# A change to a kernel

A Trainium2 kernel in Tile. Each change is traced through the code before it is run; then its result is given, and at the end why.

## The inputs

From the reference program:

~~~python
D_MODEL = 1024
BATCH = 1
SEQ = 512
DEPTH = 2
CHUNK = 64
N_MEM = 256
D_MIX = D_MODEL
D_A = D_MIX // 2
D_B = D_MIX - D_A
HGRN_KDIM = 128
HGRN_HEADS = D_A // HGRN_KDIM
HGRN_VDIM = D_A // HGRN_HEADS
POOL_WINDOWS = (2, 4, 8, 16)
POOL_GROUPS = len(POOL_WINDOWS)
POOL_CH = D_B // POOL_GROUPS
D_IN = 4 * D_A + D_B
D_FF = ((8 * D_MODEL // 3) + 127) // 128 * 128
XA_HEADS = 4
XA_HEAD_DIM = D_MODEL // XA_HEADS
EPS = 1e-6
kernel_name = 'hymba_hgrn2_pool_macaron_memxattn'
_drawn_inputs = setup_inputs
def setup_inputs(seed: int = 0) -> dict:
    key = jax.random.key(seed)
    ks = jax.random.split(key, 24)
    f32 = jnp.float32
    def nrm(k, shape, scale):
        return jax.random.normal(k, shape, f32) * scale
    def gain(k, shape):
        return 1.0 + 0.1 * jax.random.normal(k, shape, f32)
    L, D, F = DEPTH, D_MODEL, D_FF
    return {
        'x': nrm(ks[0], (BATCH, SEQ, D), 1.0),
        'mem': nrm(ks[1], (BATCH, N_MEM, D), 1.0),
        'ffn1_norm': gain(ks[2], (L, D)),
        'ffn1_w1': nrm(ks[3], (L, D, F), D ** -0.5),
        'ffn1_w3': nrm(ks[4], (L, D, F), D ** -0.5),
        'ffn1_w2': nrm(ks[5], (L, F, D), F ** -0.5),
        'mix_norm': gain(ks[6], (L, D)),
        'w_in': nrm(ks[7], (L, D, D_IN), D ** -0.5),
        'lb_logits': nrm(ks[8], (L, D_A), 1.0),
        'hgrn_norm': gain(ks[9], (L, D_A)),
        'pool_w': nrm(ks[10], (L, POOL_GROUPS, POOL_CH, POOL_CH), POOL_CH ** -0.5),
        'pool_scale': gain(ks[11], (L, D_B)),
        'w_out': nrm(ks[12], (L, D_MIX, D), D_MIX ** -0.5),
        'xa_norm': gain(ks[13], (L, D)),
        'mem_norm': gain(ks[14], (L, D)),
        'xa_wq': nrm(ks[15], (L, D, D), D ** -0.5),
        'xa_wkv': nrm(ks[16], (L, D, 2 * D), D ** -0.5),
        'xa_wo': nrm(ks[17], (L, D, D), D ** -0.5),
        'ffn2_norm': gain(ks[18], (L, D)),
        'ffn2_w1': nrm(ks[19], (L, D, F), D ** -0.5),
        'ffn2_w3': nrm(ks[20], (L, D, F), D ** -0.5),
        'ffn2_w2': nrm(ks[21], (L, F, D), F ** -0.5),
        'final_norm': gain(ks[22], (D,)),
    }
def setup_inputs(seed=0):
    import zlib
    import numpy as np
    out = dict(_drawn_inputs(seed))
    spreads = {}
    factors = {'xa_norm': 4.622, 'mem_norm': 3.164}
    for name, (base, spread) in spreads.items():
        noise = np.random.default_rng([zlib.crc32(name.encode()), seed]).standard_normal(out[name].shape)
        drawn = base * np.exp(spread * noise) if base else spread * noise
        out[name] = __import__('jax').numpy.asarray(drawn.astype(out[name].dtype))
    for name, factor in factors.items():
        out[name] = (out[name] * factor).astype(out[name].dtype)
    return out
~~~

## The kernel

This version passes the check below. Parts that the changes do not touch are left out, as marked.

~~~python
from contextlib import ExitStack
import concourse.bass as bass
import concourse.tile as tile
from concourse import mybir
from concourse.masks import make_identity
from concourse._compat import with_exitstack
F32 = mybir.dt.float32
F32R = mybir.dt.float32r
I32 = mybir.dt.int32
AF = mybir.ActivationFunctionType
ALU = mybir.AluOpType
AX = mybir.AxisListType
P = 128
D = 1024
T = 512
M = 256
L = 2
NK = D // P
NT = T // P
DA = 512
H = 4
FF = 2816
NJ = FF // P
# ... lines 24 to 30 stand in the diff
    nc = tc.nc
    pe, act, dve, pool = nc.tensor, nc.scalar, nc.vector, nc.gpsimd
    const = ctx.enter_context(tc.tile_pool(name="const", bufs=1))
    wp = ctx.enter_context(tc.tile_pool(name="wp", bufs=3))
    hp = ctx.enter_context(tc.tile_pool(name="hp", bufs=16))
    sp = ctx.enter_context(tc.tile_pool(name="sp", bufs=19))
    tp = ctx.enter_context(tc.tile_pool(name="tp", bufs=2))
    sm = ctx.enter_context(tc.tile_pool(name="sm", bufs=3))
    pacc = ctx.enter_context(tc.tile_pool(name="pacc", bufs=4, space=bass.MemoryType.PSUM))
    pp = ctx.enter_context(tc.tile_pool(name="pp", bufs=4, space=bass.MemoryType.PSUM))
    def acc_tile():
# ... lines 42 to 149 stand in the diff
        mss = sm.tile([P, 2], F32, tag="mss", name="mss", bufs=1)
        for i in range(2):
            t = s_tile([P, D], F32, "mraw")
            nc.scalar.dma_start(t, ap["mem"][0, i * P:(i + 1) * P, :])
            junk = s_tile([P, D], F32, "mjunk")
            act.activation(junk, t, AF.Square, accum_out=mss[:, i:i + 1])
            mr.append(t)
        mrs = sm.tile([P, 2], F32, tag="mrs", name="mrs", bufs=1)
        dve.tensor_scalar(mss, mss, 1.0 / D, EPS, op0=ALU.mult, op1=ALU.add)
# ... lines 159 to 164 stand in the diff
                for i in range(2):
# ... lines 166 to 182 stand in the diff
                self.sq = s
            else:
# ... lines 185 to 220 stand in the diff
                for c, e in todo:
                    a = (whl[0][:, e, c * P:(c + 1) * P], whl[1][:, e, c * P:(c + 1) * P])
                    mm3(accs[c], a, parts[g[e]], start=gi == 0 and e == 0, stop=last and e == n - 1)
# ... lines 224 to 279 stand in the diff
        def levels():
            tot = f
            for m in (1, 2, 4, 8, 16, 32, 64, 128, 256):
                nb = T // (2 * m)
                tots = [None, None]
                for g in range(2):
                    if m == 1:
                        for hh in range(2):
                            ps = ps_tile()
                            for i in range(NT):
                                sl = slice(i * P, (i + 1) * P)
                                pe.matmul(ps[:, sl], kg[g][:, hh, sl], q[g][:, hh, sl], start=True, stop=True)
                            dve.tensor_tensor(atd[g][:, hh], ps.rearrange("p (i t) -> p i t", t=P),
                                              ident.rearrange("p (o t) -> p o t", o=1).broadcast_to([P, NT, P]), op=ALU.mult)
                            yield
                    if m <= 32:
                        ps = ps_tile()
                        for hh in range(2):
                            for i in range(NT):
                                sl = slice(i * P, (i + 1) * P)
                                rhs = qf[g][:, hh, sl].rearrange("p (b e j) -> p b e j", e=2, j=m)[:, :, 1, :]
                                o = ps[:, (hh * NT + i) * 64:(hh * NT + i + 1) * 64]
                                pe.matmul(o, kg[g][:, hh, sl], rhs, start=True, stop=True)
                        for hh in range(2):
                            o = atd[g][:, hh].rearrange("p i (b e j) -> p i b e j", e=2, j=m)
                            src = ps[:, hh * 256:(hh + 1) * 256].rearrange("p (i b j) -> p i b j", i=NT, j=m)
# ... lines 306 to 312 stand in the diff
                            for i in range(NT):
                                a = kg[g][:, hh, i * P:i * P + 64]
                                b = qf[g][:, hh, i * P + 64:(i + 1) * P]
# ... lines 316 to 322 stand in the diff
                            off[2 * g + hh] = s_tile([P, 768], F32, "off")
                            for e in range(2):
                                a = kg[g][:, hh, 2 * e * P:(2 * e + 1) * P]
                                b = qf[g][:, hh, (2 * e + 1) * P:(2 * e + 2) * P]
                                pe.matmul(ps[:, (hh * 2 + e) * P:(hh * 2 + e + 1) * P], a, b, start=True, stop=True)
# ... lines 328 to 334 stand in the diff
                            for e in range(2):
# ... lines 336 to 342 stand in the diff
                        qv = qf[g].rearrange("p h (b e j) -> p h b e j", e=2, j=m)
                        for hh in range(2):
                            dve.tensor_tensor(kv[:, hh, :, 0, :], kv[:, hh, :, 0, :],
                                              tv[:, hh, :, 1:2].broadcast_to([P, nb, m]), op=ALU.mult)
                            dve.tensor_tensor(qv[:, hh, :, 1, :], qv[:, hh, :, 1, :],
                                              tv[:, hh, :, 0:1].broadcast_to([P, nb, m]), op=ALU.mult)
# ... lines 349 to 354 stand in the diff
            for _ in range(n):
                next(lev, None)
        step(2)
# ... lines 358 to 364 stand in the diff
            act.activation(t3, t1, AF.Sigmoid)
            pool.tensor_tensor(sg[h // 2][:, h % 2], t1, t3, op=ALU.mult)
# ... lines 367 to 375 stand in the diff
                    sl = slice(i * P, (i + 1) * P)
                    mm3(accs[i], (norm.h[k][0][:, sl], norm.h[k][1][:, sl]), (wh[:, e], wl[:, e]),
                        start=k == 0, stop=k == NK - 1)
            step(2)
# ... lines 380 to 389 stand in the diff
            for t in (u, sa, sb):
                pool.memset(t[:, :16], 0.0)
            dve.tensor_tensor(u[:, 16:], ps, r, op=ALU.mult)
            src, dst, w_ = u, sa, 1
            while w_ < win:
# ... lines 395 to 415 stand in the diff
            col = [0, 384, 640]
            for i in range(NT):
                if i < 3:
# ... lines 419 to 448 stand in the diff
            t = s_tile([P, 2, 2, M], F32R, "mn")
            for e in range(2):
                k = 2 * k2 + e
                split(t[:, 0, e], t[:, 1, e], memT[:, k], scale=vcol("mem_norm", l, k))
                mn.append((t[:, 0, e], t[:, 1, e]))
# ... lines 454 to 468 stand in the diff
        sr = sm.tile([P, NT], F32, tag="sr", name="sr", bufs=2)
        dve.tensor_scalar(sr, norm.col, XSCALE, None, op0=ALU.mult)
        pr = []
        for i in range(NT):
            sl = slice(i * P, (i + 1) * P)
            pi = s_tile([P, XH, M], F32, "p")
            mx = sm.tile([P, XH], F32, tag="mx", name="mx")
            su = sm.tile([P, XH], F32, tag="su", name="su")
            for hp_ in range(2):
                ps = ps_tile()
                for hh in range(2):
                    h = 2 * hp_ + hh
                    for c in range(2):
                        x = qT[2 * h + c]
                        mm3(ps[:, hh * M:(hh + 1) * M], (x[0][:, sl], x[1][:, sl]), kT[2 * h + c], start=c == 0, stop=c == 1)
                dve.reduce_max(mx[:, 2 * hp_:2 * hp_ + 2], ps.rearrange("p (h m) -> p h m", m=M), axis=AX.X)
                nb_ = mx[:, 2 * hp_:2 * hp_ + 2]
                dve.tensor_scalar(nb_, nb_, sr[:, i:i + 1], -1.0, op0=ALU.mult, op1=ALU.mult)
                for hh in range(2):
                    h = 2 * hp_ + hh
                    act.activation(pi[:, h], ps[:, hh * M:(hh + 1) * M], AF.Exp, bias=mx[:, h:h + 1], scale=sr[:, i:i + 1],
                                   accum_out=su[:, h:h + 1])
            dve.reciprocal(su, su)
            for h in range(XH):
                dve.tensor_scalar(pi[:, h], pi[:, h], su[:, h:h + 1], None, op0=ALU.mult)
            pr.append(pi)
# ... lines 495 to 557 stand in the diff
_OUTS = [((1, 512, 1024), 'float32')]
def kernel(**inputs):
    import numpy as _np
    import concourse.bacc as _bacc
    import concourse.tile as _tile
    from concourse import mybir as _mybir
    from concourse.bass_utils import run_bass_kernel_spmd as _run
    nc = _bacc.Bacc("TRN2", target_bir_lowering=False, num_devices=1)
    arrays, args = {}, {}
    for name in _INS:
        a = _np.ascontiguousarray(inputs[name])
        arrays[f"in_{name}_dram"] = a
        args[name] = nc.dram_tensor(f"in_{name}_dram", a.shape, _mybir.dt.from_np(a.dtype), kind="ExternalInput").ap()
    outs = []
    for i, (shape, dtype) in enumerate(_OUTS):
        dt = _mybir.dt.from_np(_np.dtype(dtype))
        outs.append(nc.dram_tensor(f"out_{i}_dram", shape, dt, kind="ExternalOutput").ap())
# ... lines 575 to 578 left out
~~~

## The check

Each version is built for the chip and then run in the instruction-level simulator with its race detector on. The run must end, and the outputs must be finite and agree with the reference within bounds. A version can fail by a data race, a semaphore race, a deadlock, NaN or inf, wrong values, a read of memory that it has not written, or a refusal by the build. The simulator fills memory that was never written with NaN and refuses most reads of bytes that still belong to an earlier tile. Tile gives a tile its slot at its first write; tiles of one tag take their slots in the order in which the code first writes them, while other ready work may be reordered; a deadlock over slots is found when the kernel is built.

## Change 1, to the kernel above

~~~diff
--- before.py
+++ after.py
@@ -24,7 +24,7 @@
 EPS = 1e-6
 XH = 4
 XSCALE = 256.0 ** -0.5
-VECS = [("ffn1_norm", 8), ("mix_norm", 8), ("xa_norm", 8), ("mem_norm", 8), ("ffn2_norm", 8),
+VECS = [("mix_norm", 8), ("xa_norm", 8), ("mem_norm", 8), ("ffn2_norm", 8),
         ("hgrn_norm", 4), ("pool_scale", 4), ("lb_logits", 4)]
 @with_exitstack
 def trunk_kernel(ctx: ExitStack, tc: tile.TileContext, ap: dict, out: bass.AP):
@@ -42,108 +42,164 @@
         return pacc.tile([P, 512], F32, tag="acc", name="acc")
     def ps_tile():
         return pp.tile([P, 512], F32, tag="ps", name="ps")
-    def h_tile(dt=F32R):
-        return hp.tile([P, 512], dt, tag="h", name="h")
+    def h_tile():
+        return hp.tile([P, 512], F32R, tag="h", name="h")
     def s_tile(shape, dt, name):
         return sp.tile(shape, dt, tag="s", name=name)
-    def split(hi, lo, src, scale=None, src2=None):
+    def split(hi, lo, src, scale=None):
         if scale is None:
             act.copy(hi, src)
             dve.tensor_tensor(lo, src, hi.bitcast(F32), op=ALU.subtract)
         else:
             act.activation(hi, src, AF.Copy, scale=scale)
             dve.scalar_tensor_tensor(lo, src, scale, hi.bitcast(F32), op0=ALU.mult, op1=ALU.subtract)
-    def load_w(src, shape):
-        n = 1
-        for s in shape[1:]:
-            n *= s
-        raw = wp.tile([P, 1024], F32, tag="raw", name="raw", bufs=4)
-        hi = wp.tile([P, 1024], F32R, tag="whi", name="whi")
-        lo = wp.tile([P, 1024], F32R, tag="wlo", name="wlo")
-        rv = raw[:, :n]
-        if len(shape) == 3:
-            rv = rv.rearrange("p (a b) -> p a b", b=shape[2])
-        nc.sync.dma_start(rv, src)
-        split(hi[:, :n], lo[:, :n], raw[:, :n])
-        hv, lv = hi[:, :n], lo[:, :n]
-        if len(shape) == 3:
-            hv = hv.rearrange("p (a b) -> p a b", b=shape[2])
-            lv = lv.rearrange("p (a b) -> p a b", b=shape[2])
-        return hv, lv
     def mm3(o, a, b, start, stop):
         pe.matmul(o, a[0], b[0], start=start, stop=False)
         pe.matmul(o, a[0], b[1], start=False, stop=False)
         pe.matmul(o, a[1], b[0], start=False, stop=stop)
+    class Weights:
+        RAW, HL = 4, 3
+        def __init__(self):
+            self.src, self.raw, self.hl, self.at = [], {}, {}, 0
+        def cols(self, w, c):
+            self.src.append((w.rearrange("(k p) f -> p k f", p=P)[:, :, c * P:(c + 1) * P], NK, P))
+        def rows(self, w, k, n, lo, hi):
+            self.src.append((w.rearrange("(k p) d -> p k d", p=P)[:, k:k + n, lo:hi], n, hi - lo))
+        def project(self, w, nk, order=None):
+            for half in range(2):
+                for g in groups(nk, order):
+                    self.rows(w, g[0], len(g), half * 512, (half + 1) * 512)
+        def load(self, i):
+            if i < len(self.src) and i not in self.raw:
+                src, a, b = self.src[i]
+                t = wp.tile([P, 1024], F32, tag="raw", name="raw", bufs=self.RAW)
+                nc.sync.dma_start(t[:, :a * b].rearrange("p (a b) -> p a b", b=b), src)
+                self.raw[i] = t
+        def cut(self, i):
+            if i < len(self.src) and i not in self.hl:
+                self.load(i)
+                _, a, b = self.src[i]
+                hi = wp.tile([P, 1024], F32R, tag="whi", name="whi", bufs=self.HL)
+                lo = wp.tile([P, 1024], F32R, tag="wlo", name="wlo", bufs=self.HL)
+                n = a * b
+                split(hi[:, :n], lo[:, :n], self.raw[i][:, :n])
+                self.hl[i] = tuple(t[:, :n].rearrange("p (a b) -> p a b", b=b) for t in (hi, lo))
+        def next(self):
+            i = self.at
+            self.at += 1
+            for j in range(i, i + self.HL):
+                self.cut(j)
+            for j in range(i, i + self.HL + self.RAW):
+                self.load(j)
+            return self.hl.pop(i)
+    def groups(nk, order=None):
+        order = list(order or range(nk))
+        return [order[i:i + 2] for i in range(0, nk, 2)]
+    wts = Weights()
+    MIX_OUT = [4, 5, 6, 7, 0, 1, 2, 3]
+    POOL_ORDER = [3, 2, 1, 0]
+    for l in range(L):
+        for w1, w3, w2 in (("ffn1_w1", "ffn1_w3", "ffn1_w2"), ("ffn2_w1", "ffn2_w3", "ffn2_w2")):
+            for half in range(2):
+                n = NJ // 2
+                for j in range(half * n, (half + 1) * n):
+                    wts.cols(ap[w1][l], j)
+                    wts.cols(ap[w3][l], j)
+                wts.project(ap[w2][l][half * n * P:(half + 1) * n * P, :], n)
+            if w1 == "ffn1_w1":
+                for c in (4, 5, 6, 7, 0, 1, 2, 3, 12, 13, 14, 15):
+                    wts.cols(ap["w_in"][l], c)
+                for k in range(0, NK, 2):
+                    wts.rows(ap["w_in"][l], k, 2, 2 * DA, 3 * DA)
+                for g in POOL_ORDER:
+                    wts.cols(ap["w_in"][l], 16 + g)
+                wts.project(ap["w_out"][l], NK, MIX_OUT)
+                for c in range(NK):
+                    wts.cols(ap["xa_wkv"][l], c)
+                for c in range(NK):
+                    wts.cols(ap["xa_wq"][l], c)
+                for k in range(NK):
+                    wts.rows(ap["xa_wkv"][l], k, 1, D, 2 * D)
+                wts.project(ap["xa_wo"][l], NK)
+    xT = [const.tile([P, T], F32, name=f"xT{d}") for d in range(NK)]
+    vraw1 = s_tile([16, P], F32, "vraw1")
+    nc.scalar.dma_start(vraw1, ap["ffn1_norm"].rearrange("l (r c) -> (l r) c", c=P))
+    xr = []
+    for c in range(4):
+        t = s_tile([P, NT, 256], F32, "xraw")
+        nc.sync.dma_start(t, ap["x"][0].rearrange("(i p) d -> p i d", p=P)[:, :, c * 256:(c + 1) * 256])
+        xr.append(t)
+        if c == 1:
+            wts.load(0)
+    wts.load(1)
     ident = const.tile([P, P], F32, name="ident")
     make_identity(nc, ident)
     ones = const.tile([P, P], F32, name="ones")
     pool.memset(ones, 1.0)
     nhalf = const.tile([P, 4], F32, name="nhalf")
     pool.memset(nhalf, -0.5)
-    masks = {}
-    for m in (1, 2, 4, 8, 16, 32):
-        nb = 64 // m
-        mk = const.tile([P, 64], F32, name=f"mask{m}")
-        mv = mk.rearrange("p (b i) -> p b i", i=m)
-        pool.memset(mk, 1.0)
-        pool.affine_select(out=mv, in_=mv, compare_op=ALU.is_ge, fill=0.0, base=0,
-                           pattern=[[-2 * m, nb], [0, m]], channel_multiplier=1)
-        pool.affine_select(out=mv, in_=mv, compare_op=ALU.is_ge, fill=0.0, base=m - 1,
-                           pattern=[[2 * m, nb], [0, m]], channel_multiplier=-1)
-        masks[m] = mk.bitcast(I32)
-    cnt = const.tile([P, 16], F32, name="cnt")
-    cnt_i = const.tile([P, 16], I32, name="cnt_i")
-    pool.iota(cnt_i, pattern=[[1, 16]], base=1, channel_multiplier=0)
-    dve.tensor_copy(cnt, cnt_i)
-    dve.reciprocal(cnt, cnt)
-    vraw = sm.tile([P, P], F32, tag="vraw", name="vraw", bufs=1)
-    pool.memset(vraw, 0.0)
+    vec1 = const.tile([P, 16], F32, name="vec1")
+    vps = ps_tile()
+    pe.transpose(vps[:, :16], vraw1, ident[:16, :16])
+    dve.tensor_copy(vec1, vps[:, :16])
+    vec = const.tile([P, P], F32, name="vec")
     vrow = {}
-    at = 0
-    for name, n in VECS:
-        for l in range(L):
-            vrow[name, l] = at
-            at += n
-        nc.scalar.dma_start(vraw[at - L * n:at, :], ap[name].rearrange("l (r c) -> (l r) c", c=P))
-    vrow["final_norm", 0] = at
-    nc.scalar.dma_start(vraw[at:at + 8, :], ap["final_norm"].rearrange("(r c) -> r c", c=P))
-    at += 8
-    vec = const.tile([P, P], F32, name="vec")
-    vps = ps_tile()
-    pe.transpose(vps[:, :P], vraw, ident)
-    dve.tensor_copy(vec, vps[:, :P])
     def vcol(name, l, i):
+        if name == "ffn1_norm":
+            return vec1[:, 8 * l + i:8 * l + i + 1]
         c = vrow[name, l] + i
         return vec[:, c:c + 1]
+    def turn_x(d):
+        ps = ps_tile()
+        for i in range(NT):
+            pe.transpose(ps[:, i * P:(i + 1) * P], xr[d // 2][:, i, (d % 2) * P:(d % 2 + 1) * P], ident)
+        dve.tensor_copy(xT[d], ps)
+    masks = {}
+    cnt = const.tile([P, 16], F32, name="cnt")
     lbt = const.tile([P, L, H], F32, name="lbt")
     olb = const.tile([P, L, H], F32, name="olb")
-    lg = [vec[:, vrow["lb_logits", l]:vrow["lb_logits", l] + H] for l in range(L)]
-    lmx = sm.tile([P, H], F32, tag="lmx", name="lmx", bufs=1)
-    le = sm.tile([P, L, H], F32, tag="le", name="le", bufs=1)
-    lsum = sm.tile([P, H], F32, tag="lsum", name="lsum", bufs=1)
-    dve.tensor_tensor(lmx, lg[0], lg[1], op=ALU.max)
-    for l in range(L):
-        dve.tensor_tensor(le[:, l], lg[l], lmx, op=ALU.subtract)
-    act.activation(le, le, AF.Exp)
-    dve.tensor_tensor(lsum, le[:, 0], le[:, 1], op=ALU.add)
-    dve.reciprocal(lsum, lsum)
-    for l in range(L):
-        dve.tensor_tensor(le[:, l], le[:, l], lsum, op=ALU.mult)
-    dve.tensor_tensor(lbt[:, 0], le[:, 0], le[:, 0], op=ALU.subtract)
-    dve.tensor_tensor(lsum, le[:, 0], le[:, 1], op=ALU.add)
-    dve.tensor_tensor(lbt[:, 1], lsum, le[:, 0], op=ALU.subtract)
-    dve.tensor_scalar(olb, lbt, -1.0, 1.0, op0=ALU.mult, op1=ALU.add)
-    xT = [const.tile([P, T], F32, name=f"xT{d}") for d in range(NK)]
-    xr = []
-    for i in range(NT):
-        t = s_tile([P, D], F32, "xraw")
-        nc.sync.dma_start(t, ap["x"][0, i * P:(i + 1) * P, :])
-        xr.append(t)
-    for d in range(NK):
-        ps = ps_tile()
-        for i in range(NT):
-            pe.transpose(ps[:, i * P:(i + 1) * P], xr[i][:, d * P:(d + 1) * P], ident)
-        dve.tensor_copy(xT[d], ps)
+    def constants():
+        for m in (1, 2, 4, 8, 16, 32):
+            nb = 64 // m
+            mk = const.tile([P, 64], F32, name=f"mask{m}")
+            mv = mk.rearrange("p (b i) -> p b i", i=m)
+            pool.memset(mk, 1.0)
+            pool.affine_select(out=mv, in_=mv, compare_op=ALU.is_ge, fill=0.0, base=0,
+                               pattern=[[-2 * m, nb], [0, m]], channel_multiplier=1)
+            pool.affine_select(out=mv, in_=mv, compare_op=ALU.is_ge, fill=0.0, base=m - 1,
+                               pattern=[[2 * m, nb], [0, m]], channel_multiplier=-1)
+            masks[m] = mk.bitcast(I32)
+        cnt_i = sm.tile([P, 16], I32, tag="cnt_i", name="cnt_i", bufs=1)
+        pool.iota(cnt_i, pattern=[[1, 16]], base=1, channel_multiplier=0)
+        dve.tensor_copy(cnt, cnt_i)
+        dve.reciprocal(cnt, cnt)
+        vraw = s_tile([P, P], F32, "vraw")
+        pool.memset(vraw, 0.0)
+        at = 0
+        for name, n in VECS:
+            for l in range(L):
+                vrow[name, l] = at
+                at += n
+            nc.scalar.dma_start(vraw[at - L * n:at, :], ap[name].rearrange("l (r c) -> (l r) c", c=P))
+        vps = ps_tile()
+        pe.transpose(vps[:, :P], vraw, ident)
+        dve.tensor_copy(vec, vps[:, :P])
+        lg = [vec[:, vrow["lb_logits", l]:vrow["lb_logits", l] + H] for l in range(L)]
+        lmx = sm.tile([P, H], F32, tag="lmx", name="lmx", bufs=1)
+        le = sm.tile([P, L, H], F32, tag="le", name="le", bufs=1)
+        lsum = sm.tile([P, H], F32, tag="lsum", name="lsum", bufs=1)
+        dve.tensor_tensor(lmx, lg[0], lg[1], op=ALU.max)
+        for l in range(L):
+            dve.tensor_tensor(le[:, l], lg[l], lmx, op=ALU.subtract)
+        act.activation(le, le, AF.Exp)
+        dve.tensor_tensor(lsum, le[:, 0], le[:, 1], op=ALU.add)
+        dve.reciprocal(lsum, lsum)
+        for l in range(L):
+            dve.tensor_tensor(le[:, l], le[:, l], lsum, op=ALU.mult)
+        dve.tensor_tensor(lbt[:, 0], le[:, 0], le[:, 0], op=ALU.subtract)
+        dve.tensor_tensor(lsum, le[:, 0], le[:, 1], op=ALU.add)
+        dve.tensor_tensor(lbt[:, 1], lsum, le[:, 0], op=ALU.subtract)
+        dve.tensor_scalar(olb, lbt, -1.0, 1.0, op0=ALU.mult, op1=ALU.add)
     memT = const.tile([P, NK, M], F32, name="memT")
     def prepare_mem():
         mr = []
@@ -159,6 +215,7 @@
         pool.tensor_tensor(mrs, mss, nhalf[:, :2], op=ALU.pow)
         for i in range(2):
             dve.tensor_scalar(mr[i], mr[i], mrs[:, i:i + 1], None, op0=ALU.mult)
+        yield
         for d2 in range(NK // 2):
             ps = ps_tile()
             for e in range(2):
@@ -166,17 +223,38 @@
                     d = 2 * d2 + e
                     pe.transpose(ps[:, e * M + i * P:e * M + (i + 1) * P], mr[i][:, d * P:(d + 1) * P], ident)
             dve.tensor_copy(memT[:, 2 * d2:2 * d2 + 2, :], ps.rearrange("p (a b) -> p a b", b=M))
+            if d2 % 2:
+                yield
+    def col_rsqrt(sq, inv, tag):
+        ps = acc_tile()
+        for i in range(NT):
+            pe.matmul(ps[:, i:i + 1], sq[:, i * P:(i + 1) * P], ones[:, 0:1], start=True, stop=True)
+        v = sm.tile([P, NT], F32, tag="v", name="v")
+        dve.tensor_scalar(v, ps[:, :NT], inv, EPS, op0=ALU.mult, op1=ALU.add)
+        col = sm.tile([P, NT], F32, tag=tag, name=tag)
+        pool.tensor_tensor(col, v, nhalf, op=ALU.pow)
+        return col
+    def diagonals(col):
+        dg = tp.tile([P, NT, P], F32, tag="sqa", name="dg")
+        for i in range(NT):
+            dve.tensor_scalar(dg[:, i], ident, col[:, i:i + 1], None, op0=ALU.mult)
+        return dg
+    def col_to_row(dg):
+        pr = acc_tile()
+        pe.matmul(pr, ones, dg.rearrange("p a b -> p (a b)"), start=True, stop=True)
+        return pr
     class Norm:
-        def __init__(self, gain, l, row=True, parts=True):
-            self.gain, self.l, self.row, self.parts = gain, l, row, parts
+        def __init__(self, gain, l, row=True):
+            self.gain, self.l, self.row = gain, l, row
             self.h = [None] * NK
             self.sq = None
-            self.n = 0
+            self.ticks = 0
+            self.waiting = []
+            self.r = self.col = None
         def add(self, d):
-            if self.parts:
-                hi, lo = h_tile(), h_tile()
-                split(hi, lo, xT[d], scale=vcol(self.gain, self.l, d))
-                self.h[d] = (hi, lo)
+            hi, lo = h_tile(), h_tile()
+            split(hi, lo, xT[d], scale=vcol(self.gain, self.l, d))
+            self.h[d] = (hi, lo)
             s = tp.tile([P, T], F32, tag="sq", name="sq")
             act.activation(s, xT[d], AF.Square)
             if self.sq is None:
@@ -185,36 +263,33 @@
                 a = tp.tile([P, T], F32, tag="sqa", name="sqa")
                 pool.tensor_tensor(a, self.sq, s, op=ALU.add)
                 self.sq = a
-            self.n += 1
-            if self.n == NK:
-                self.finish()
-        def finish(self):
-            ps = ps_tile()
-            for i in range(NT):
-                pe.matmul(ps[:, i:i + 1], self.sq[:, i * P:(i + 1) * P], ones[:, 0:1], start=True, stop=True)
-            v = sm.tile([P, NT], F32, tag="v", name="v")
-            dve.tensor_scalar(v, ps[:, :NT], 1.0 / D, EPS, op0=ALU.mult, op1=ALU.add)
-            self.col = sm.tile([P, NT], F32, tag="rcol", name="rcol")
-            pool.tensor_tensor(self.col, v, nhalf, op=ALU.pow)
-            if self.row:
-                dg = tp.tile([P, NT, P], F32, tag="sqa", name="dg")
-                for i in range(NT):
-                    dve.tensor_scalar(dg[:, i], ident, self.col[:, i:i + 1], None, op0=ALU.mult)
-                pr = ps_tile()
-                pe.matmul(pr, ones, dg.rearrange("p a b -> p (a b)"), start=True, stop=True)
+        def tick(self):
+            self.ticks += 1
+            if self.ticks == 2:
+                self.col = col_rsqrt(self.sq, 1.0 / D, "rcol")
+                if self.row:
+                    self.dg = diagonals(self.col)
+            if self.ticks == 3 and self.row:
+                pr = col_to_row(self.dg)
                 self.r = tp.tile([P, T], F32, tag="rrow", name="rrow")
                 act.copy(self.r, pr)
-    def project(w, nk, parts, f, after, order=None, per=2):
-        order = list(order or range(nk))
-        groups = [order[i:i + per] for i in range(0, nk, per)]
-        wv = w.rearrange("(k p) d -> p k d", p=P)
+                for fn in self.waiting:
+                    fn()
+        def then(self, fn):
+            if self.r is None:
+                self.waiting.append(fn)
+            else:
+                fn()
+    def project(nk, parts, f, after, order=None, tiles=(ps_tile, acc_tile), between=()):
+        gs = groups(nk, order)
+        between = list(between)
+        late = []
         for half in range(2):
-            accs = [acc_tile() for _ in range(4)]
-            for gi, g in enumerate(groups):
-                whl = []
+            accs = [tiles[half]() for _ in range(4)]
+            for gi, g in enumerate(gs):
+                whl = wts.next()
                 n = len(g)
-                whl = load_w(wv[:, g[0]:g[0] + n, half * 512:(half + 1) * 512], [P, n, 512])
-                last = gi == len(groups) - 1
+                last = gi == len(gs) - 1
                 todo = [(c, e) for e in range(n) for c in range(4)]
                 if last:
                     todo = [(c, e) for c in range(4) for e in range(n)]
@@ -224,56 +299,76 @@
                     if last and e == n - 1:
                         d = half * 4 + c
                         dve.scalar_tensor_tensor(xT[d], accs[c], f, xT[d], op0=ALU.mult, op1=ALU.add)
+                        if half:
+                            after(d)
+                        else:
+                            late.append(d)
+                if between:
+                    between.pop(0)()
+                if half:
+                    for d in late[:2]:
                         after(d)
-    def col_chunk(w, c):
-        return load_w(w.rearrange("(k p) f -> p k f", p=P)[:, :, c * P:(c + 1) * P], [P, NK, P])
-    def col_matmul(ps, whl, parts, n=T):
+                    late = late[2:]
+    def col_matmul(ps, parts, n=T, before=None):
+        whl = wts.next()
         for k in range(NK):
+            if before:
+                before(k)
             mm3(ps[:, :n], (whl[0][:, k, :], whl[1][:, k, :]), parts[k], start=k == 0, stop=k == NK - 1)
-    def ffn(l, w1, w3, w2, norm, after):
+    def ffn(norm, after, before=None, between=None):
+        n = NJ // 2
         for half in range(2):
             a = []
-            for jj in range(NJ // 2):
-                j = half * (NJ // 2) + jj
-                c1 = col_chunk(w1[l], j)
+            for jj in range(n):
                 p1 = ps_tile()
-                col_matmul(p1, c1, norm.h)
+                col_matmul(p1, norm.h, before=before if half == 0 and jj == 0 else None)
+                norm.tick()
                 t1 = tp.tile([P, T], F32, tag="t1", name="t1")
-                dve.tensor_tensor(t1, p1, norm.r, op=ALU.mult)
-                act.activation(t1, t1, AF.Silu)
-                c3 = col_chunk(w3[l], j)
+                def left(p1=p1, t1=t1):
+                    dve.tensor_tensor(t1, p1, norm.r, op=ALU.mult)
+                    act.activation(t1, t1, AF.Silu)
+                norm.then(left)
                 p3 = ps_tile()
-                col_matmul(p3, c3, norm.h)
+                col_matmul(p3, norm.h)
+                norm.tick()
                 t3 = tp.tile([P, T], F32, tag="t3", name="t3")
-                dve.tensor_tensor(t3, p3, norm.r, op=ALU.mult)
-                pool.tensor_tensor(t3, t1, t3, op=ALU.mult)
                 ahl = s_tile([P, 2, T], F32R, "ahl")
-                split(ahl[:, 0], ahl[:, 1], t3)
+                def right(p3=p3, t1=t1, t3=t3, ahl=ahl):
+                    dve.tensor_tensor(t3, p3, norm.r, op=ALU.mult)
+                    pool.tensor_tensor(t3, t1, t3, op=ALU.mult)
+                    split(ahl[:, 0], ahl[:, 1], t3)
+                norm.then(right)
                 a.append((ahl[:, 0], ahl[:, 1]))
-            n = NJ // 2
-            project(w2[l][half * n * P:(half + 1) * n * P, :], n, a, 0.5,
-                    after if half else (lambda d: None))
+                if between:
+                    next(between, None)
+            if half and after is None:
+                return a
+            project(n, a, 0.5, after if half else (lambda d: None))
     def mix(l, norm, after):
-        w = ap["w_in"][l]
-        r = norm.r
         f = [s_tile([P, 2, T], F32, "f") for _ in range(2)]
         kg = [s_tile([P, 2, T], F32, "kg") for _ in range(2)]
         q = [s_tile([P, 2, T], F32, "q") for _ in range(2)]
         qf = [s_tile([P, 2, T], F32, "qf") for _ in range(2)]
         atd = [s_tile([P, 2, NT, P], F32, "atd") for _ in range(2)]
+        pw = s_tile([P, 4, P], F32, "pw")
+        nc.sync.dma_start(pw, ap["pool_w"][l].rearrange("g c d -> c g d"))
         for h in range(H):
             ps = ps_tile()
-            col_matmul(ps, col_chunk(w, 4 + h), norm.h)
-            z = tp.tile([P, T], F32, tag="t1", name="z")
-            sn = tp.tile([P, T], F32, tag="t3", name="sn")
-            dve.tensor_tensor(z, ps, r, op=ALU.mult)
-            act.activation(sn, z, AF.Sigmoid, scale=-1.0)
-            act.activation(z, z, AF.Sigmoid)
-            dve.tensor_scalar(f[h // 2][:, h % 2], z, olb[:, l, h:h + 1], lbt[:, l, h:h + 1], op0=ALU.mult, op1=ALU.add)
-            dve.tensor_scalar(kg[h // 2][:, h % 2], sn, olb[:, l, h:h + 1], None, op0=ALU.mult)
+            col_matmul(ps, norm.h)
+            norm.tick()
+            def forget(h=h, ps=ps):
+                z = tp.tile([P, T], F32, tag="t1", name="z")
+                sn = tp.tile([P, T], F32, tag="t3", name="sn")
+                dve.tensor_tensor(z, ps, norm.r, op=ALU.mult)
+                act.activation(sn, z, AF.Sigmoid, scale=-1.0)
+                act.activation(z, z, AF.Sigmoid)
+                dve.tensor_scalar(f[h // 2][:, h % 2], z, olb[:, l, h:h + 1], lbt[:, l, h:h + 1], op0=ALU.mult, op1=ALU.add)
+                dve.tensor_scalar(kg[h // 2][:, h % 2], sn, olb[:, l, h:h + 1], None, op0=ALU.mult)
+            norm.then(forget)
+        r = norm.r
         for h in range(H):
             ps = ps_tile()
-            col_matmul(ps, col_chunk(w, h), norm.h)
+            col_matmul(ps, norm.h)
             dve.tensor_tensor(q[h // 2][:, h % 2], ps, r, op=ALU.mult)
             pool.tensor_tensor(qf[h // 2][:, h % 2], q[h // 2][:, h % 2], f[h // 2][:, h % 2], op=ALU.mult)
         off = [None] * H
@@ -306,7 +401,6 @@
                             mk = masks[m].rearrange("p (b j) -> p b j", j=m)
                             for i in range(NT):
                                 dve.copy_predicated(o[:, i, :, 1, :], mk, src[:, i])
-                        yield
                     elif m == 64:
                         ps = ps_tile()
                         for hh in range(2):
@@ -316,7 +410,6 @@
                                 pe.matmul(ps[0:64, (hh * NT + i) * 64:(hh * NT + i + 1) * 64], a, b, start=True, stop=True)
                         dve.tensor_copy(atd[g][0:64, :, :, 64:128].rearrange("p h i t -> p (h i) t"),
                                         ps[0:64, :].rearrange("p (x t) -> p x t", t=64))
-                        yield
                     elif m == 128:
                         ps = ps_tile()
                         for hh in range(2):
@@ -328,7 +421,6 @@
                         for hh in range(2):
                             act.copy(off[2 * g + hh][:, 0:128], ps[:, hh * 256:hh * 256 + 128])
                             act.copy(off[2 * g + hh][:, 640:768], ps[:, hh * 256 + 128:hh * 256 + 256])
-                        yield
                     else:
                         for hh in range(2):
                             ps = ps_tile()
@@ -336,7 +428,6 @@
                                 pe.matmul(ps[:, e * 256:(e + 1) * 256], kg[g][:, hh, e * P:(e + 1) * P],
                                           qf[g][:, hh, 256:512], start=True, stop=True)
                             act.copy(off[2 * g + hh][:, 128:640], ps)
-                        yield
                     if m < 256:
                         tv = tot[g].rearrange("p h (b e) -> p h b e", e=2)
                         kv = kg[g].rearrange("p h (b e j) -> p h b e j", e=2, j=m)
@@ -349,6 +440,7 @@
                         nt_ = s_tile([P, 2, nb], F32, "tot") if m == 1 else sm.tile([P, 2, nb], F32, tag=f"tot{m}", name="tot", bufs=2)
                         dve.tensor_tensor(nt_, tv[:, :, :, 0], tv[:, :, :, 1], op=ALU.mult)
                         tots[g] = nt_
+                    yield
                 tot = tots
         lev = levels()
         def step(n=1):
@@ -358,7 +450,7 @@
         sg = [s_tile([P, 2, T], F32, "sg") for _ in range(2)]
         for h in range(H):
             ps = ps_tile()
-            col_matmul(ps, col_chunk(w, 12 + h), norm.h)
+            col_matmul(ps, norm.h)
             t1 = tp.tile([P, T], F32, tag="t1", name="gz")
             t3 = tp.tile([P, T], F32, tag="t3", name="gs")
             dve.tensor_tensor(t1, ps, r, op=ALU.mult)
@@ -367,9 +459,8 @@
             step(2)
         v = [s_tile([P, 2, DA], F32, "v") for _ in range(2)]
         accs = [acc_tile() for _ in range(NT)]
-        wv = w.rearrange("(k p) f -> p k f", p=P)
         for k2 in range(NK // 2):
-            wh, wl = load_w(wv[:, 2 * k2:2 * k2 + 2, 2 * DA:3 * DA], [P, 2, DA])
+            wh, wl = wts.next()
             for e in range(2):
                 k = 2 * k2 + e
                 for i in range(NT):
@@ -380,10 +471,11 @@
         for i in range(NT):
             dve.tensor_scalar(v[i // 2][:, i % 2], accs[i], norm.col[:, i:i + 1], None, op0=ALU.mult)
         parts = [None] * NK
-        for g in range(4):
+        pts = {}
+        for g in POOL_ORDER:
             win = 2 ** (g + 1)
             ps = ps_tile()
-            col_matmul(ps, col_chunk(w, 16 + g), norm.h)
+            col_matmul(ps, norm.h)
             u = tp.tile([P, 16 + T], F32, tag="u", name="u", bufs=1)
             sa = tp.tile([P, 16 + T], F32, tag="sa", name="sa", bufs=1)
             sb = tp.tile([P, 16 + T], F32, tag="sb", name="sb", bufs=1)
@@ -395,21 +487,22 @@
                 pool.tensor_tensor(dst[:, 16:], src[:, 16:], src[:, 16 - w_:16 + T - w_], op=ALU.add)
                 src, dst = dst, (sb if dst is sa else sa)
                 w_ *= 2
-            pt = tp.tile([P, T], F32, tag="t1", name="pt")
+            pt = tp.tile([P, T], F32, tag="t1" if g % 2 else "t3", name="pt")
             dve.scalar_tensor_tensor(pt, src[:, 16:], 1.0 / win, u[:, 16:], op0=ALU.mult, op1=ALU.subtract)
             dve.tensor_tensor(pt[:, :win], src[:, 16:16 + win], cnt[:, :win], op=ALU.mult)
             dve.tensor_tensor(pt[:, :win], pt[:, :win], u[:, 16:16 + win], op=ALU.subtract)
-            pw = sm.tile([P, P], F32, tag="pw", name="pw", bufs=2)
-            nc.sync.dma_start(pw, ap["pool_w"][l, g])
-            ps2 = ps_tile()
-            pe.matmul(ps2, pw, pt, start=True, stop=True)
-            hi, lo = h_tile(), h_tile()
-            split(hi, lo, ps2, scale=vcol("pool_scale", l, g))
-            parts[4 + g] = (hi, lo)
-            step(2)
+            pts[g] = pt
+            step(1)
         for _ in lev:
             pass
-        for h in range(H):
+        def pooled(g):
+            ps = ps_tile()
+            pe.matmul(ps, pw[:, g], pts[g], start=True, stop=True)
+            hi, lo = h_tile(), h_tile()
+            split(hi, lo, ps, scale=vcol("pool_scale", l, g))
+            parts[4 + g] = (hi, lo)
+        o, sq, dg = [None] * H, [None] * H, [None] * H
+        def read(h):
             ps = ps_tile()
             d0 = atd[h // 2][:, h % 2]
             vs = [v[i // 2][:, i % 2, h * P:(h + 1) * P] for i in range(NT)]
@@ -419,30 +512,22 @@
                     n = (3 - i) * P
                     pe.matmul(ps[:, (i + 1) * P:], vs[i], off[h][:, col[i]:col[i] + n], start=i == 0, stop=False)
                 pe.matmul(ps[:, i * P:(i + 1) * P], vs[i], d0[:, i], start=False, stop=i == NT - 1)
-            sq = tp.tile([P, T], F32, tag="sq", name="osq")
-            act.activation(sq, ps, AF.Square)
-            o = tp.tile([P, T], F32, tag="t1", name="o")
-            dve.scalar_tensor_tensor(o, ps, vcol("hgrn_norm", l, h), sg[h // 2][:, h % 2], op0=ALU.mult, op1=ALU.mult)
-            ro = row_rsqrt(sq, 1.0 / P)
-            dve.tensor_tensor(o, o, ro, op=ALU.mult)
+            sq[h] = tp.tile([P, T], F32, tag="sq", name="osq")
+            act.activation(sq[h], ps, AF.Square)
+            o[h] = tp.tile([P, T], F32, tag="t1" if h % 2 else "t3", name="o")
+            dve.scalar_tensor_tensor(o[h], ps, vcol("hgrn_norm", l, h), sg[h // 2][:, h % 2], op0=ALU.mult, op1=ALU.mult)
+        def scale(h):
+            dg[h] = diagonals(col_rsqrt(sq[h], 1.0 / P, "ocol"))
+        def emit(h):
+            pr = col_to_row(dg[h])
+            dve.tensor_tensor(o[h], o[h], pr, op=ALU.mult)
             hi, lo = h_tile(), h_tile()
-            split(hi, lo, o)
+            split(hi, lo, o[h])
             parts[h] = (hi, lo)
-        project(ap["w_out"][l], NK, parts, 1.0, after, order=[4, 5, 6, 7, 0, 1, 2, 3])
-    def row_rsqrt(sq, inv):
-        ps = ps_tile()
-        for i in range(NT):
-            pe.matmul(ps[:, i:i + 1], sq[:, i * P:(i + 1) * P], ones[:, 0:1], start=True, stop=True)
-        v = sm.tile([P, NT], F32, tag="v", name="v")
-        dve.tensor_scalar(v, ps[:, :NT], inv, EPS, op0=ALU.mult, op1=ALU.add)
-        col = sm.tile([P, NT], F32, tag="ocol", name="ocol")
-        pool.tensor_tensor(col, v, nhalf, op=ALU.pow)
-        dg = tp.tile([P, NT, P], F32, tag="sqa", name="dg")
-        for i in range(NT):
-            dve.tensor_scalar(dg[:, i], ident, col[:, i:i + 1], None, op0=ALU.mult)
-        pr = ps_tile()
-        pe.matmul(pr, ones, dg.rearrange("p a b -> p (a b)"), start=True, stop=True)
-        return pr
+        pooled(3), pooled(2), read(0), pooled(1), read(1), scale(0), pooled(0), read(2), scale(1), emit(0)
+        read(3), scale(2), emit(1)
+        project(NK, parts, 1.0, after, order=MIX_OUT, tiles=(acc_tile, ps_tile),
+                between=[lambda: (scale(3), emit(2)), lambda: emit(3)])
     def xattn(l, norm, after):
         mn = []
         for k2 in range(NK // 2):
@@ -454,15 +539,17 @@
         kT = []
         for c in range(NK):
             ps = ps_tile()
-            col_matmul(ps, col_chunk(ap["xa_wkv"][l], c), mn, n=M)
+            col_matmul(ps, mn, n=M)
             if c % 2 == 0:
                 t = s_tile([P, 2, 2, M], F32R, "kT")
             split(t[:, 0, c % 2], t[:, 1, c % 2], ps[:, :M])
             kT.append((t[:, 0, c % 2], t[:, 1, c % 2]))
+            if c % 3 == 2:
+                norm.tick()
         qT = []
         for c in range(NK):
             ps = ps_tile()
-            col_matmul(ps, col_chunk(ap["xa_wq"][l], c), norm.h)
+            col_matmul(ps, norm.h)
             t = s_tile([P, 2, T], F32R, "qT")
             split(t[:, 0], t[:, 1], ps)
             qT.append((t[:, 0], t[:, 1]))
@@ -495,63 +582,108 @@
         v = [(s_tile([P, D], F32R, "vh"), s_tile([P, D], F32R, "vl")) for _ in range(2)]
         accs = [acc_tile() for _ in range(4)]
         for k in range(NK):
-            wh, wl = load_w(ap["xa_wkv"][l][k * P:(k + 1) * P, D:2 * D], [P, D])
-            for i in range(2):
-                sl = slice(i * P, (i + 1) * P)
-                for hf in range(2):
-                    cs = slice(hf * 512, (hf + 1) * 512)
-                    mm3(accs[2 * i + hf], (mn[k][0][:, sl], mn[k][1][:, sl]), (wh[:, cs], wl[:, cs]), start=k == 0, stop=k == NK - 1)
-        for i in range(2):
+            wh, wl = wts.next()
+            last = k == NK - 1
             for hf in range(2):
                 cs = slice(hf * 512, (hf + 1) * 512)
-                split(v[i][0][:, cs], v[i][1][:, cs], accs[2 * i + hf])
+                for i in range(2):
+                    sl = slice(i * P, (i + 1) * P)
+                    mm3(accs[2 * hf + i], (mn[k][0][:, sl], mn[k][1][:, sl]), (wh[:, 0, cs], wl[:, 0, cs]),
+                        start=k == 0, stop=last)
+                    if last:
+                        split(v[i][0][:, cs], v[i][1][:, cs], accs[2 * hf + i])
         parts = []
-        for h in range(XH):
-            pT = []
+        pT = {}
+        def turn(h):
+            pT[h] = []
             for mc in range(2):
                 ps = ps_tile()
                 for i in range(NT):
                     pe.transpose(ps[:, i * P:(i + 1) * P], pr[i][:, h, mc * P:(mc + 1) * P], ident)
                 t = s_tile([P, 2, T], F32R, "pT")
                 split(t[:, 0], t[:, 1], ps)
-                pT.append((t[:, 0], t[:, 1]))
+                pT[h].append((t[:, 0], t[:, 1]))
+        def read(h):
             for dc in range(2):
-                ps = ps_tile()
+                ps = acc_tile()
                 cs = slice(h * 256 + dc * P, h * 256 + (dc + 1) * P)
                 for mc in range(2):
-                    mm3(ps, (v[mc][0][:, cs], v[mc][1][:, cs]), pT[mc], start=mc == 0, stop=mc == 1)
+                    mm3(ps, (v[mc][0][:, cs], v[mc][1][:, cs]), pT[h][mc], start=mc == 0, stop=mc == 1)
                 hi, lo = h_tile(), h_tile()
                 split(hi, lo, ps)
                 parts.append((hi, lo))
-        project(ap["xa_wo"][l], NK, parts, 1.0, after)
+        turn(0), turn(1), read(0), turn(2), read(1), turn(3), read(2), read(3)
+        project(NK, parts, 1.0, after)
+    def finish(a):
+        n = len(a)
+        gain = s_tile([P, D], F32, "gain")
+        nc.scalar.dma_start(gain, ap["final_norm"].rearrange("(o d) -> o d", o=1).broadcast_to([P, D]))
+        y = [s_tile([P, D], F32, "y") for _ in range(NT)]
+        ss = sm.tile([P, NT, 2], F32, tag="fss", name="fss", bufs=1)
+        for i in range(NT):
+            for hf in range(2):
+                ps = ps_tile()
+                for c in range(4):
+                    pe.transpose(ps[:, c * P:(c + 1) * P], xT[hf * 4 + c][:, i * P:(i + 1) * P], ident)
+                act.copy(y[i][:, hf * 512:(hf + 1) * 512], ps)
+        gs = groups(n)
+        tiles = (acc_tile, ps_tile)
+        for half in range(2):
+            cs = slice(half * 512, (half + 1) * 512)
+            accs = [tiles[half]() for _ in range(NT)]
+            for gi, g in enumerate(gs):
+                whl = wts.next()
+                last = gi == len(gs) - 1
+                todo = [(i, e) for e in range(len(g)) for i in range(NT)]
+                if last:
+                    todo = [(i, e) for i in range(NT) for e in range(len(g))]
+                for i, e in todo:
+                    sl = slice(i * P, (i + 1) * P)
+                    x = a[g[e]]
+                    mm3(accs[i], (x[0][:, sl], x[1][:, sl]), (whl[0][:, e], whl[1][:, e]),
+                        start=gi == 0 and e == 0, stop=last and e == len(g) - 1)
+                    if last and e == len(g) - 1:
+                        yi = y[i][:, cs]
+                        dve.scalar_tensor_tensor(yi, accs[i], 0.5, yi, op0=ALU.mult, op1=ALU.add)
+                        sq = tp.tile([P, 512], F32, tag="sq", name="fsq")
+                        act.activation(sq, yi, AF.Square, accum_out=ss[:, i, half:half + 1])
+                        (dve if half else pool).tensor_tensor(yi, yi, gain[:, cs], op=ALU.mult)
+                        if half:
+                            v = sm.tile([P, 1], F32, tag="fv", name="fv")
+                            dve.tensor_tensor(v, ss[:, i, 0:1], ss[:, i, 1:2], op=ALU.add)
+                            dve.tensor_scalar(v, v, 1.0 / D, EPS, op0=ALU.mult, op1=ALU.add)
+                            col = sm.tile([P, 1], F32, tag="fcol", name="fcol")
+                            pool.tensor_tensor(col, v, nhalf[:, 0:1], op=ALU.pow)
+                            act.activation(y[i][:, :512], y[i][:, :512], AF.Copy, scale=col)
+                            dve.tensor_scalar(yi, yi, col, None, op0=ALU.mult)
+                            nc.sync.dma_start(out[0, sl, :], y[i])
     norm = Norm("ffn1_norm", 0)
-    for d in range(NK):
-        norm.add(d)
-    prepare_mem()
+    def enter(k):
+        for d in {0: (0, 1, 2, 3), 2: (4, 5), 4: (6, 7)}.get(k, ()):
+            turn_x(d)
+            norm.add(d)
+    def early():
+        yield
+        yield
+        constants()
+        yield
+        yield from prepare_mem()
     for l in range(L):
         nxt = Norm("mix_norm", l)
-        ffn(l, ap["ffn1_w1"], ap["ffn1_w3"], ap["ffn1_w2"], norm, nxt.add)
+        if l == 0:
+            ffn(norm, nxt.add, before=enter, between=early())
+        else:
+            ffn(norm, nxt.add)
         norm, nxt = nxt, Norm("xa_norm", l, row=False)
         mix(l, norm, nxt.add)
         norm, nxt = nxt, Norm("ffn2_norm", l)
         xattn(l, norm, nxt.add)
-        norm = nxt
-        nxt = Norm("ffn1_norm", l + 1) if l + 1 < L else Norm("final_norm", 0, row=False, parts=False)
-        ffn(l, ap["ffn2_w1"], ap["ffn2_w3"], ap["ffn2_w2"], norm, nxt.add)
-        norm = nxt
-    xg = []
-    for d in range(NK):
-        t = h_tile(F32)
-        dve.tensor_scalar(t, xT[d], vcol("final_norm", 0, d), None, op0=ALU.mult)
-        xg.append(t)
-    for i in range(NT):
-        o = s_tile([P, D], F32, "o")
-        for hf in range(2):
-            ps = ps_tile()
-            for c in range(4):
-                pe.transpose(ps[:, c * P:(c + 1) * P], xg[hf * 4 + c][:, i * P:(i + 1) * P], ident)
-            dve.tensor_scalar(o[:, hf * 512:(hf + 1) * 512], ps, norm.col[:, i:i + 1], None, op0=ALU.mult)
-        nc.sync.dma_start(out[0, i * P:(i + 1) * P, :], o)
+        if l + 1 < L:
+            norm, nxt = nxt, Norm("ffn1_norm", l + 1)
+            ffn(norm, nxt.add)
+            norm = nxt
+        else:
+            finish(ffn(nxt, None))
 _INS = ['x', 'mem', 'ffn1_norm', 'ffn1_w1', 'ffn1_w3', 'ffn1_w2', 'mix_norm', 'w_in', 'lb_logits', 'hgrn_norm', 'pool_w',
         'pool_scale', 'w_out', 'xa_norm', 'mem_norm', 'xa_wq', 'xa_wkv', 'xa_wo', 'ffn2_norm', 'ffn2_w1', 'ffn2_w3',
         'ffn2_w2', 'final_norm']
~~~

### Trace

1. Hunks, in order.
   - `VECS` loses `ffn1_norm`.
   - `load_w` becomes the `Weights` stream: tags `raw` (4), `whi` and `wlo` (3).
   - The preamble is reordered: `vraw1` and `vec1` are new, `xraw` is cut by columns, and masks, `cnt`, `vec` and `lbt` move into `constants()`.
   - `prepare_mem` becomes a generator.
   - `col_rsqrt`, `diagonals` and `col_to_row` are split out, with PSUM from tag `acc`. `Norm` gets `tick` and `then`.
   - `project` gains `tiles`, `between` and `late`.
   - `ffn` and `mix` defer evacuations. The yields in `levels` move.
   - `pw` becomes one `s` tile. Pool outputs and `o` use tags `t1` and `t3`.
   - `xattn` reorders its v evacuation and the head work. `finish` replaces the tail.

2. Does the weight stream match its consumption? The stream per layer is: ffn1 w1/w3 alternating for 11 columns, w2 by half and group, both again, then `w_in` 4–7, 0–3, 12–15, four row pairs, `POOL_ORDER`, `w_out` in `MIX_OUT`, kv columns, q columns, kv rows, wo, ffn2. `mix` calls `next` for forget, q, gate, v, pool and `project(order=MIX_OUT)`; `xattn` follows with k, q, v rows and wo. `finish` uses `groups(11)` by half, as `Weights.project` does. The order agrees.

3. Can the weight slots block? At `next()` with i=0, entries 0, 1, 2 are cut and 3..6 loaded: four raw tiles. At i=1, entry 3 is cut into the `whi`/`wlo` slots of entry 0, whose matmuls were already traced. A middle trip repeats this, and at the end `i < len(self.src)` stops it. No cycle.

4. Preamble names and bytes. `vraw1` is [16,128], its DMA fills all 16 rows, and `ident[:16, :16]` matches K=16. `vec1` column 8*l+i matches "(l r)". `turn_x(d)` reads `xr[d // 2]` at offset (d % 2)*128, which is column block d. In `enter`, k=0 makes d 0..3, k=2 makes 4, 5 and k=4 makes 6, 7; each `parts[k]` exists before its matmul. `constants()` runs at the third `next(between, None)`, jj=2 of half 0, before `vcol("mix_norm", ...)` is traced in the half-1 project. `memT` is complete at the sixth.

5. Deferred evacuation in `ffn`. Ticks 1 and 2 leave `p1` and `p3` of jj=0 in `ps`, and `p1` of jj=1 is the third. Tick 2 takes one `acc` tile, tick 3 another, then `left` and `right` run. Three of four `ps` slots are held at most, and the previous project's half 1, on `acc`, is evacuated without needing this norm. `t1` and `t3` are first written in code order. `forget` in `mix` holds three `ps` tiles too, and `r = norm.r` comes after tick 3. Closed.

6. `h` tag, 16 slots, in the w_out project. `parts` holds 16. In half 1, gi=0 ends the use of `parts[4]`, `parts[5]`, giving four slots for `after(0)`, `after(1)`; gi=1 likewise for 2 and 3. In the last group `after(6)` needs slots freed by the c=3 matmuls, which come later in code but do not depend on it, so they can go ahead. No cycle there.

7. `s` tag, 19 slots, in `mix`: `pw`, f 2, kg 2, q 2, qf 2, atd 2, tot 2, sg 1 give 14 at most before f and q end. Later pw, kg, qf, atd, sg, v and off make 15. The yields of `levels` total 22; the steps take 2+8+8+4=22. Fine.

8. `tp` tags at the end of `mix`. `pts[3]`, `pts[1]` are in `t1` and `pts[2]`, `pts[0]` in `t3`. `pooled(3), pooled(2)` come before `read(0)`, whose o is in `t3`; `pooled(1)` precedes `read(1)`. Each tag stays at two. For `osq`: read 0, read 1, scale 0, read 2, scale 1, read 3 holds two. `dg` also holds two.

9. PSUM tag `acc` at the same place. Question: who holds the four `pacc` slots while `between` runs? The pool is made with `name="pacc", bufs=4`. Before the project, scale 0, scale 1, emit 0, scale 2 and emit 1 each take one `acc` tile and release it. Then comes `tiles=(acc_tile, ps_tile)`, so half 0 executes `accs = [tiles[half]() for _ in range(4)]` with `acc_tile`.
   - gi=0, g=[4, 5]: e=0 writes accs 0, 1, 2, 3. All four `acc` slots are now taken.
   - `between.pop(0)()` then calls `scale(3), emit(2)`. `scale(3)` calls `col_rsqrt`, whose first line is `ps = acc_tile()`: a fifth live tile of a four-slot tag. `emit(2)` calls `col_to_row` with `pr = acc_tile()`: a sixth.
   - gi=1, g=[6, 7], then `emit(3)`: a further `acc` tile.
   - gi=2, g=[0, 1]: ready, since emits 0 and 1 preceded the project.
   - gi=3, g=[2, 3]: needs `parts[2]` from `emit(2)` and `parts[3]` from `emit(3)`.

10. Can any of the four be released earlier? Each `accs[c]` is read only by the `dve.scalar_tensor_tensor(xT[d], accs[c], ...)` under `if last and e == n - 1`, after gi=3's matmuls. Those need `parts[3]`, which needs `dg[3]`, made from the column that `scale(3)` computes in its `acc` tile. That tile waits for a slot held by `accs`. The circle is closed: accs release → gi=3 → emit(2), emit(3) → acc slot → accs release.

11. Could reordering escape it? First writes within a tag keep code order, and accs 0..3 are written at gi=0, before `scale(3)`. The gi=0 matmuls depend only on `pooled` outputs and weights, so nothing lets `scale(3)` overtake them. The `ps` tag being free does not help, because both helpers name `acc_tile`.

12. Remaining places. In `xattn`, the row=False norm takes its `acc` at the second tick, with none held. `read(h)` takes `acc` tiles one at a time before the project, whose half 0 is on `ps`. `finish` has 11 ahl, gain and four y: 16 of 19; `ss[:, i]` is written in both halves before the sum. The fp32 operands go to DVE, ACT and PE as before, and GpSimd touches only SBUF (the Trainium skill's PSUM page bars it from PSUM): `yi`, `gain`, `v` and `nhalf` are SBUF.

13. Weighing. The one fault found is the slot cycle on `acc` in the first layer's `mix`, present on every schedule and met while the kernel is built. No space or operand refusal shows in front of it: the SBUF changes are small and drop tiles as well as add them. The forecast is a deadlock over PSUM slots.

Verdict before the run: it deadlocks (chance of passing: 3 in 100).

### Result

The version deadlocked.

~~~text
DeadlockException: Deadlock detected!
Tile sb_11387 (needed by I-11390, InstMemset from kernel.py::483) is waiting for a slot of tag 'sb' (without tag= or offset=, a tile's tag is its name) of pool 'tp' (bufs=1); all of that tag's slots are held by sb_11324.
Tile sa_11386 (needed by I-11389, InstMemset from kernel.py::483) is waiting for a slot of tag 'sa' (without tag= or offset=, a tile's tag is its name) of pool 'tp' (bufs=1); all of that tag's slots are held by sa_11323.
Tile u_11385 (needed by I-11388, InstMemset from kernel.py::483) is waiting for a slot of tag 'u' (without tag= or offset=, a tile's tag is its name) of pool 'tp' (bufs=1); all of that tag's slots are held by u_11322.
Tile acc_3996 (needed by I-3997, InstMatmult from kernel.py::231) is waiting for a slot of tag 'acc' (without tag= or offset=, a tile's tag is its name) of pool 'pacc' (bufs=4); all of that tag's slots are held by acc_3962, acc_3963, acc_3964, acc_3965.
Tile whi_4242 (needed by I-4244, InstTensorCopy from kernel.py::51) is waiting for a slot of tag 'whi' (without tag= or offset=, a tile's tag is its name) of pool 'wp' (bufs=3); all of that tag's slots are held by whi_4017, whi_4166, whi_4212.
Tile ps_4328 (needed by I-4335, InstMatmult from kernel.py::57) is waiting for a slot of tag 'ps' (without tag= or offset=, a tile's tag is its name) of pool 'pp' (bufs=4); all of that tag's slots are held by ps_4118, ps_4119, ps_4120, ps_4121.
Tile raw_4246 (needed by I-4247, InstDMACopy from kernel.py::76) is waiting for a slot of tag 'raw' (without tag= or offset=, a tile's tag is its name) of pool 'wp' (bufs=4); all of that tag's slots are held by raw_4088, raw_4126, raw_4170, raw_4216.
If the tiles on a line above must be live at the same time, raise bufs= for their tag or give some of them another tag.
  line 707, in kernel: with _tile.TileContext(nc) as tc:
~~~

## Trying a fix

Step 9 found it: `acc_3962` to `acc_3965` are half 0's `accs`, and `acc_3996`, needed at line 231, is the `col_rsqrt` tile of `scale(3)`. Half 1 likewise holds `ps_4118` to `ps_4121`. Half 0 must leave `acc` free; swapping `tiles` does so for both helpers.

~~~diff
--- before.py
+++ after.py
@@ -527,5 +527,5 @@
         pooled(3), pooled(2), read(0), pooled(1), read(1), scale(0), pooled(0), read(2), scale(1), emit(0)
         read(3), scale(2), emit(1)
-        project(NK, parts, 1.0, after, order=MIX_OUT, tiles=(acc_tile, ps_tile),
+        project(NK, parts, 1.0, after, order=MIX_OUT, tiles=(ps_tile, acc_tile),
                 between=[lambda: (scale(3), emit(2)), lambda: emit(3)])
     def xattn(l, norm, after):
~~~

Half 0 now holds four `ps` slots, while `scale(3)`, `emit(2)` and `emit(3)` take `acc` tiles one after another and release them before half 1 asks for four. The tiles of `read` in `ps` drain without the project, and the first `acc` tile of the next norm waits only for half 1's evacuation. No space is added. The remaining risk is a fault later in the program that the deadlock hid, such as in `finish`. Chance of passing: 87 in 100.

The patched version passed the check.

The run confirms that the swap cures the slot cycle, though not on a chip. Its price is that half 0 now shares `ps` with the `read` tiles, so its four accumulators have all their slots only after those tiles have drained. "Half 0 must leave `acc` free" is too strong: taking the helpers off `acc` would also break the cycle. "waits only for half 1's evacuation" holds for the slot; the matmul also needs `self.sq`. No other call of `project` passes `between`.

## Why change 1 failed

The section on the check gives the deciding rule: tiles of one tag are first written in code order. With `bufs=4`, a helper whose result the last group needs cannot take a fifth `acc` tile behind four live accumulators.

Before the change, `row_rsqrt` took its tiles from `ps`, and each head was finished before `project` took its accumulators, so nothing inside the loop asked for a further `acc` tile.

On a chip. The build stops while the instructions are being ordered, so no program exists and nothing reaches a chip.

The trace in hindsight. The forecast was right, by the real cause. Step 9 decided it, step 10 closed the circle, and step 11 ruled out an escape by reordering. Recounting confirms the 22 yields of `levels` against 2+8+8+4 steps, the 15 late `s` tiles, and the 16 of 19 in `finish`. The failing build could not fully test the doubts closed in steps 5 to 8 and 12. The patched version passed with those lines unchanged, which bears them out for the check. No step rested on left-out lines.

To carry over. When work is interleaved into an accumulation loop, count the slots of every tag the loop already holds, and check whether the interleaved helper takes the same tag while its result is needed before those slots are released.
